# A change to a kernel

A Trainium2 kernel in raw Bass. Each change is traced through the code before it is run; then its result is given, and at the end why.

## The inputs

From the reference program:

~~~python
D_MODEL = 1024
BATCH = 1
SEQ = 1024
DEPTH = 1
D_MIX = D_MODEL
SSM_WIDTH = D_MIX // 2
SSM_GROUP = 16
SSM_GROUPS = SSM_WIDTH // SSM_GROUP
SSM_STATE = 64
MLA_HEADS = 4
QK_NOPE = 128
QK_ROPE = 64
QK_DIM = QK_NOPE + QK_ROPE
V_HEAD = 128
MLA_WIDTH = MLA_HEADS * V_HEAD
Q_LORA = 256
KV_LORA = 128
PLE_DIM = 256
ROPE_THETA = 10000.0
Q_BLOCK = 128
LN_EPS = 1e-5
RMS_EPS = 1e-6
DT_MIN = 1e-3
DT_MAX = 1e-1
MAX_POS_OFFSET = 4096
DEEPNORM_ALPHA = (2 * DEPTH) ** 0.25
DEEPNORM_BETA = (8 * DEPTH) ** -0.25
IN_SPLITS = (SSM_WIDTH, SSM_WIDTH, Q_LORA, KV_LORA, QK_ROPE, MLA_WIDTH)
D_IN = sum(IN_SPLITS)
IN_SPLIT_POINTS = tuple(int(v) for v in np.cumsum(IN_SPLITS)[:-1])
GRID_W = 64
HEAD_DIM = 64
N_HEADS_DIL = 8
N_HEADS_NA = 8
WIDTH_DIL = N_HEADS_DIL * HEAD_DIM
WIDTH_NA = N_HEADS_NA * HEAD_DIM
DIL_PATTERNS = ((128, 1), (512, 4), (2048, 16))
QUERY_BLOCK = 64
NA_ROWS_MAX = 8
NA_COLS = 16
T5_BUCKETS = 32
T5_MAX_DISTANCE = 1024
D_FF = 2816
CONV_WIDTH = 3
def setup_inputs(seed=0):
    out = dict(first_inputs(seed))
    for name, value in second_inputs(seed + 1).items():
        if name != "x":
            out[name + "_2"] = value
    return out
def setup_inputs(seed=0):
    import zlib
    import numpy as np
    out = dict(_drawn_inputs(seed))
    spreads = {}
    factors = {'a_re': 64.0,
     'a_im': 64.0,
     'log_dt': 64.0,
     'b_re': 64.0,
     'b_im': 64.0,
     'c_re': 64.0,
     'c_im': 64.0,
     'b_glu': 8.0,
     'q_norm_g': 8.0,
     'kv_norm_g': 8.0,
     'g_mix_2': 8.0,
     'g_ffn_2': 3.758,
     'conv_b_2': 8.0,
     'g_final_2': 2.704}
    for name, (base, spread) in spreads.items():
        noise = np.random.default_rng([zlib.crc32(name.encode()), seed]).standard_normal(out[name].shape)
        drawn = base * np.exp(spread * noise) if base else spread * noise
        out[name] = __import__('jax').numpy.asarray(drawn.astype(out[name].dtype))
    for name, factor in factors.items():
        out[name] = (out[name] * factor).astype(out[name].dtype)
    return out
~~~

## The kernel

This version passes the check below. Parts that the changes do not touch are left out, as marked.

~~~python
import math
from contextlib import ExitStack
import numpy as np
import concourse.bass as bass
from concourse import mybir
F32 = mybir.dt.float32
I32 = mybir.dt.int32
F32R = mybir.dt.float32r
ALU = mybir.AluOpType
ACT = mybir.ActivationFunctionType
P = 128
SEQ = 1024
# ... lines 13 to 15 left out
PAGE = 1024
# ... lines 17 to 21 left out
GROUPS, GC, STATE = 32, 16, 64
PAIRS = GROUPS // 2
# ... lines 24 to 28 left out
N_UP = 22
# ... lines 30 to 43 left out
def program(nc, t, out):
    with ExitStack() as ctx:
        sems = {}
        def S(name):
            if name not in sems:
                sems[name] = ctx.enter_context(nc.semaphore(name))
            return sems[name]
# ... lines 51 to 53 left out
        def cols(a, b, parts=P):
            if b <= FRONT * PAGE:
                return front[0:parts, a:b]
            return back[0:parts, a - FRONT * PAGE:b - FRONT * PAGE]
# ... lines 58 to 60 left out
        ps = ctx.enter_context(nc.psum_tensor("ps", [P, 8, BANK], F32))
        def sb(name, cols, dt=F32):
            return ctx.enter_context(nc.sbuf_tensor(f"sb_{name}", [P, cols], dt))
        def page(a, n=1, off=0):
            return cols(a * PAGE + off, (a + n) * PAGE + off)
# ... lines 66 to 73 left out
        eps = sb("eps", 2)
# ... lines 75 to 80 left out
        ones_q = sb("ones_q", P)
        ones_kv = sb("ones_kv", P)
        ada_raw = sb("ada_raw", 48)
        pick = sb("pick", P)
# ... lines 85 to 91 left out
        XN = pages(4, FT)
        XS = pages(12, 4)
        SS = page(12, 4).rearrange("p (i q n) -> p i q n", i=2, q=PAIRS)
# ... lines 95 to 102 left out
        UU = page(28, 4).rearrange("p (g n) -> p g n", g=GROUPS)
# ... lines 104 to 106 left out
        TM = page(36, 4).rearrange("p (g n) -> p g n", g=GROUPS)
        CP = cols(40 * PAGE, 40 * PAGE + 2 * PAIRS * 144).rearrange("p (i q n) -> p i q n", i=2, q=PAIRS)
# ... lines 109 to 116 left out
        COS, SIN = page(48), page(49)
# ... lines 118 to 213 left out
        DVE_STEP = {n: i + 1 for i, n in enumerate((
# ... lines 215 to 278 left out
        def attention_dve(dve, A, bufs, items, per_turn, turns, scale, before):
            SBUF, PTB = bufs
            n, step, used = len(items), 0, 0
            for what in steps_of(items, per_turn, turns):
# ... lines 283 to 295 left out
                if i < n:
                    bias, w = items[i][1:3]
# ... lines 298 to 324 left out
        def attention_act(act, A, bufs, items, scale):
            SBUF, PTB = bufs
            n = len(items)
            for i in range(n + LAG):
                if i < n:
# ... lines 330 to 333 left out
                    act.activation(SBUF[i % NSB][:, 0:w], SBUF[i % NSB][:, 0:w], ACT.Exp,
                                   bias=stat[:, 4 + i % 4:5 + i % 4], scale=scale,
# ... lines 336 to 611 left out
        def tiles_to(N, k):
            names = list(NORMS)
            return sum(NORMS[x] for x in names[:names.index(N)]) + k
        def norms_to(N):
            return list(NORMS).index(N) + 1
# ... lines 617 to 621 left out
        def sum_tiles(pe, bank, ones_, x, start, stop):
            for j in range(4):
                mm = pe.matmul(ps[32 * j:32 * j + 32, bank, 0:256], ones_[:, 0:32], x[:, 256 * j:256 * j + 256],
                               start=start, stop=stop)
            return mm
        def spread_tiles(pe, x, bank=4):
# ... lines 628 to 631 left out
        def norm_pe(pe, N, kts, src, ones_, centered, T, ready=None, parts=FT):
# ... lines 633 to 640 left out
                pe.wait_ge(S("norm_square"), tiles_to(N, k + 1))
                sum_tiles(pe, 2, ones_, T[k % 2], k == 0, k == kts - 1).then_inc(S("norm_square_used"), 1)
            pe.wait_ge(S("norm_rstd"), norms_to(N))
            spread_tiles(pe, T[2][:, 256:512]).then_inc(S("norm_spread"), 1)
# ... lines 645 to 668 left out
                sum_tiles(pe, 0, ones[:], T[k % 2], False, k == FT - 1).then_inc(S("norm_square_used"), 1)
            pe.wait_ge(S("norm_rstd"), norms_to(N))
            spread_tiles(pe, T[2][:, 256:512]).then_inc(S("norm_spread"), 1)
# ... lines 672 to 680 left out
        def final_sum_pe(pe, h):
            pe.wait_ge(S("tile_added"), added_to("final", 3))
            pe.wait_ge(S("x4_ready"), 5 if h == 0 else 8)
            for m in range(-1, 4):
                if m >= 0:
                    pe.wait_ge(S("norm_square"), final_squares(h, m))
# ... lines 687 to 690 left out
            mm.then_inc(S("norm_square_used"), 1)
        def final_spread_pe(pe, h):
            pe.wait_ge(S("norm_rstd"), norms_to("final") + h)
# ... lines 694 to 697 left out
            mm.then_inc(S("norm_spread"), 1)
        def final_square_act(act, h, m):
            act.wait_ge(S("x4_ready"), 4 + 4 * h + m + 1)
            if h:
                act.wait_ge(S("norm_square_used"), final_summed(0))
            act.activation(FINAL_SQUARES[m], half_of(X4[:, 4 + m, :], h), ACT.Square).then_inc(S("norm_square"), 1)
        def final_root_act(act, h):
            act.wait_ge(S("norm_square_used"), final_summed(h))
            at = slice(64 * h, 64 * h + 64)
            act.activation(FINAL_STD[at, 0:256], ps[at, FINAL_SUM[h], 0:256], ACT.Sqrt, bias=eps[at, 1:2])\
                .then_inc(S("norm_std"), 1)
# ... lines 709 to 713 left out
        def final_rstd_dve(dve, h):
            dve.wait_ge(S("norm_std"), norms_to("final") + h)
            at = slice(64 * h, 64 * h + 64)
            dve.reciprocal(FINAL_STD[at, 0:256], FINAL_STD[at, 0:256]).then_inc(S("norm_rstd"), 1)
        def final_scale_dve(dve, h, k):
            dve.wait_ge(S("norm_spread"), norms_to("final") + h)
            x = half_of(X4[:, k, :], h).rearrange("p (j t) -> p j t", j=2)
            dve.scalar_tensor_tensor(x, x, V("g_final", k), FINAL_SPREAD[h], ALU.mult, ALU.mult)\
                .then_inc(S("norm_ready"), 1)
        def root_act(act, N, T, epscol):
            act.wait_ge(S("norm_square_used"), summed_to(N, FT - 1))
            act.activation(T[2][:, 256:512], ps[:, 0, 0:256], ACT.Sqrt, bias=eps[:, epscol:epscol + 1])\
                .then_inc(S("norm_std"), 1)
        def squares_act(act, N, kts, src, epscol, centered, T):
            for k in range(kts):
                if centered:
                    act.wait_ge(S("norm_centred"), centred_to(N, k + 1))
                if k >= 2:
                    act.wait_ge(S("norm_square_used"), tiles_to(N, k - 1))
                act.activation(T[k % 2], src(k), ACT.Square).then_inc(S("norm_square"), 1)
            act.wait_ge(S("norm_square_used"), tiles_to(N, kts))
            act.activation(T[2][:, 256:512], ps[:, 2, 0:256], ACT.Sqrt, bias=eps[:, epscol:epscol + 1])\
                .then_inc(S("norm_std"), 1)
        def norm_act(act, N, kts, src, dst, gain, bias, epscol, centered, T):
            squares_act(act, N, kts, src, epscol, centered, T)
            for k in range(kts):
                act.wait_ge(S("norm_scaled"), tiles_to(N, k + 1))
                if bias is None:
                    act.activation(dst(k), dst(k), ACT.Copy, scale=gain(k)).then_inc(S("norm_ready"), 1)
                else:
                    act.activation(dst(k), dst(k), ACT.Identity, scale=gain(k), bias=bias(k))\
                        .then_inc(S("norm_ready"), 1)
        def norm_dve(dve, N, kts, src, dst, centered, T):
            rstd_dve(dve, N, kts, src, centered, T)
            for k in range(kts):
                dve.tensor_tensor(quarters(dst(k)), quarters(src(k)), SPREAD, ALU.mult).then_inc(S("norm_scaled"), 1)
        def rstd_dve(dve, N, kts, src, centered, T, between=None):
# ... lines 751 to 759 left out
            dve.wait_ge(S("norm_std"), norms_to(N))
            dve.reciprocal(T[2][:, 256:512], T[2][:, 256:512]).then_inc(S("norm_rstd"), 1)
            dve.wait_ge(S("norm_spread"), norms_to(N))
# ... lines 763 to 768 left out
                   ("m", 6), ("l", 5), ("m", 7), ("l", 6), ("l", 7)]
        MIX_ACT = ["root", ("y", 0), "dist", "copy", ("y", 1), ("h", 0), ("y", 2), ("h", 1), ("y", 3), ("h", 2), ("y", 4),
                   ("h", 3), ("y", 5), ("h", 4), ("y", 6), ("h", 5), ("y", 7), ("h", 6), ("h", 7)]
        def scaled_to(what):
            return tiles_to("ln_1", 0) + [x for x in MIX_DVE if x[0] in "zm" and x[1:] != "ean"].index(what) + 1
        def y_ready(k, what="y"):
# ... lines 775 to 813 stand in the diff
                dve.tensor_tensor(x, x, LATENT, ALU.mult).then_inc(S("norm_scaled"), 1)
        TEMPS_1 = (page(24), page(25), page(26))
        PP_BANK = (4, 5, 6, 7, 0, 1, 4, 5, 0, 1, 2, 0, 1, 2, 3, 2)
        def pp_half(pe, s):
            m, nt = divmod(s, 2)
            for kt in range(2):
# ... lines 820 to 823 left out
        def embed_pe(pe):
# ... lines 825 to 830 left out
            sum_tiles(pe, 3, ones[:], X_SUM, True, False)
            pe.wait_ge(S("landed3"), 16)
            sum_tiles(pe, 3, ones[:], XN[:, 6, :], False, False)
            sum_tiles(pe, 3, ones[:], XN[:, 7, :], False, True).then_inc(S("norm_mean"), 1)
# ... lines 835 to 840 left out
            for k in range(FT):
                if k == 2:
                    pp_half(pe, 10)
                pe.wait_ge(S("norm_square"), k + 1)
                sum_tiles(pe, 3, ones[:], TEMPS_1[k % 2], k == 0, k == FT - 1).then_inc(S("norm_square_used"), 1)
            pe.wait_ge(S("pp_free"), 4)
            pp_half(pe, 11)
            pe.wait_ge(S("norm_rstd"), 1)
            spread_tiles(pe, TEMPS_1[2][:, 256:512]).then_inc(S("norm_spread"), 1)
# ... lines 850 to 852 left out
            pe.wait_ge(S("norm_std"), 1)
# ... lines 854 to 856 left out
        def embed_act(act):
# ... lines 858 to 868 left out
            for k in range(FT):
                act.wait_ge(S("norm_centred"), k + 1)
                if k >= 2:
                    act.wait_ge(S("norm_square_used"), k - 1)
                act.activation(TEMPS_1[k % 2], XN[:, k, :], ACT.Square).then_inc(S("norm_square"), 1)
            projected(8, 2, 4)
            act.wait_ge(S("norm_square_used"), FT)
            act.activation(TEMPS_1[2][:, 256:512], ps[:, 3, 0:256], ACT.Sqrt, bias=eps[:, 0:1]).then_inc(S("norm_std"), 1)
# ... lines 877 to 879 left out
            for k in range(FT):
                act.wait_ge(S("norm_scaled"), k + 1)
                act.activation(XN[:, k, :], XN[:, k, :], ACT.Identity, scale=V("ln_emb_g", k), bias=V("ln_emb_b", k))\
                    .then_inc(S("norm_ready"), 1)
# ... lines 884 to 887 left out
        def embed_dve(dve, link):
# ... lines 889 to 901 left out
                    .then_inc(S("norm_centred"), 1)
            dve.wait_ge(S("norm_std"), 1)
            dve.reciprocal(TEMPS_1[2][:, 256:512], TEMPS_1[2][:, 256:512]).then_inc(S("norm_rstd"), 1)
            dve.wait_ge(S("norm_spread"), 1)
            for k in range(FT):
# ... lines 907 to 913 stand in the diff
        B_WOUT = 37
        B_WPG = B_WOUT + 16
        B_V1 = B_WPG + 16
        B_QK1 = B_V1 + 4
        B_V2 = B_QK1 + 16
# ... lines 919 to 927 left out
        class Blocks:
            def __init__(self, base, first, order, tile0, sum0, dve, dve0, act, act0):
                self.base, self.first, self.order = base, first, order
                self.at = {x: i for i, x in enumerate(self.order)}
                self.tiles, self.sums, self.paired = tile0 + 2 * first, sum0, base == B_WOUT2
                self.dve = {x: dve0 + i + 1 for i, x in enumerate(dve)}
                self.act = {x: act0 + i + 1 for i, x in enumerate(act)}
# ... lines 935 to 1010 left out
        def _(sp):
# ... lines 1012 to 1143 left out
            for h in range(2):
                for k in range(FT):
                    sp.wait_ge(S("norm_ready"), tiles_to("final", 8 * h + k + 1))
# ... lines 1147 to 1155 left out
        def _(pool):
            def ada_sum(a):
# ... lines 1158 to 1163 left out
                for s, w in enumerate((512, 256)):
# ... lines 1165 to 1168 left out
            pool.memset(TM, 0.0).then_inc(S("pool_step"), 1)
            pool.wait_ge(S("act_step"), ACT_STEP["c_ready"])
            for a in range(8):
                ada_sum(a)
            pool.wait_ge(S("dve_step"), DVE_STEP["tables_built"])
            pool.wait_ge(S("x_in_dram"), 16)
            for a in range(8, 15):
                for s in range(2 * (a - 8), min(2 * (a - 7), STEP)):
                    pool.dma_start(UU[s * GC:(s + 1) * GC, :, :],
                                   x_dram.rearrange("(g c) t -> c g t", c=GC)[:, :, s * CHUNKS:(s + 1) * CHUNKS])\
                        .then_inc(S("u_landed"), 16)
                if a == 12:
                    pool.wait_ge(S("pool_step"), POOL_STEP["tm_zero"])
                    pool.wait_ge(S("dve_step"), DVE_STEP["g_skip"])
                    for s in range(STEP):
                        pool.dma_start(TM[s * GC:(s + 1) * GC, :, s * GC:P], GSB[0:GC, :, 0:P - s * GC])\
                            .then_inc(S("tm_landed"), 16)
                ada_sum(a)
# ... lines 1187 to 1197 stand in the diff
                pool.dma_start(y_dram.rearrange("(g c) t -> c g t", c=GC)[:, :, s * CHUNKS:(s + 1) * CHUNKS],
                               UU[s * GC:(s + 1) * GC, :, :]).then_inc(S("y_in_dram"), 16)
            pool.wait_ge(S("y_in_dram"), 16 * STEP)
            pool.dma_start(YF, y_dram.rearrange("(k p) t -> p k t", p=P)).then_inc(S("yf_landed"), 16)
            pool.memset(zero[:], 0.0).then_inc(S("pool_step"), 1)
            pool.wait_ge(S("pool_step"), POOL_STEP["zero"])
            pool.wait_ge(S("glu_used"), 4)
            for k in range(4):
                pool.tensor_tensor(MH[k], GS[:, k, :], zero[:, 0:1].to_broadcast((P, PAGE)), ALU.add)\
# ... lines 1207 to 1210 left out
            def split(b, i=0, per=0):
                n, more = nth(b), KINDS[b - B_WOUT:b - B_WOUT + per].count("split")
                pool.wait_ge(S(f"w_landed{b % RING}"), i * (16 * per // RING) + 16 * (b // RING + 1))
                if (n >= 2 or per) and b < B_DOWN:
                    if 0 <= b - B_MERGE - 2 * N_GATES < 2:
                        pool.wait_ge(S("tile_done"), GATES.all_done() - 4 + 2 * (b - B_MERGE - 2 * N_GATES))
                    elif B_UP <= b < B_UP + 2:
                        pool.wait_ge(S("tile_done"), OUT.all_done() - 1 + b - B_UP)
                    elif b == B_UP + 2:
                        pool.wait_ge(S("up_low_used"), 1)
                    elif b == B_UP + 3:
                        pass
                    elif not B_WPG + 6 <= b < B_V1:
                        pool.wait_ge(S("w_used"), i * more + (B_WOUT + whole(b) - (2 if b == B_WPG + 4 else 1)))
                elif B_DOWN <= b < B_DOWN + 2:
                    pool.wait_ge(S("tile_done"), UP.all_done() - 4 + 2 * (b - B_DOWN))
                elif b == B_DOWN + N_UP - 1:
                    pool.wait_ge(S("ffn_split"), N_UP + 8)
                elif b >= B_DOWN + 2:
# ... lines 1230 to 1233 left out
                elif B_UP <= b < B_UP + 4:
                    high, low = w_parts_up(b - B_UP)
                elif b < B_DOWN + N_UP - 1:
# ... lines 1237 to 1239 left out
                if not (B_WPG + 6 <= b < B_V1 or b == B_UP + 3):
                    pool.tensor_tensor(high, raw, zero[:, 0:1].to_broadcast((P, PAGE)), ALU.add)\
# ... lines 1242 to 1337 left out
        def _(act):
# ... lines 1339 to 1341 left out
            act.activation(csilu[:], VV("c"), ACT.Silu).then_inc(S("act_step"), 1)
            act.activation(sm(3), sm(2), ACT.Exp).then_inc(S("act_step"), 1)
            act.wait_ge(S("dve_step"), DVE_STEP["dt_are"])
            act.activation(sm(6), sm(4), ACT.Exp).then_inc(S("act_step"), 1)
            act.wait_ge(S("dve_step"), DVE_STEP["theta_reduced"])
            act.activation(sm(7), sm(5), ACT.Sin).then_inc(S("act_step"), 1)
            act.activation(sm(8), sm(5), ACT.Sin, scale=0.5).then_inc(S("act_step"), 1)
            act.wait_ge(S("eps_set"), 2)
            act.activation(stat[:, 0:1], eps[:, 0:1], ACT.Sqrt)
# ... lines 1351 to 1353 left out
            act.dma_start(dsk[0:GC, :], t["dsk"]).then_inc(S("consts_landed"), 16)
            act.dma_start(rope_c[:], t["rope_c"]).then_inc(S("consts_landed"), 16)
            embed_act(act)
            def z(tile, dst, func):
                act.wait_ge(S("z_tile"), tile + 1)
# ... lines 1359 to 1362 left out
                act.activation(dst, src, func).then_inc(S("z_free"), 1)
            def ada_read(a0, n):
                act.wait_ge(S("raw_used" if a0 else "w_used"), ada_given(a0 + n - 1))
                act.activation(ada_raw[:, a0:a0 + n], ps[:, 4, 0:n], ACT.Copy, scale=float(D)).then_inc(S("ada_read"), 1)
# ... lines 1367 to 1369 left out
            act.wait_ge(S("z_free"), 4)
# ... lines 1371 to 1374 left out
            for x in range(8):
                act.wait_ge(S("ssm_ps"), x + 1)
                act.activation(PW[:, 2 * x:2 * x + 2, :, :].rearrange("p q i n -> p (q i n)"),
                               ps[:, 5 + x % 2, :], ACT.Copy).then_inc(S("ssm_ps_read"), 1)
            for x in range(8, 16):
                r, odd = (x - 8) // 2, x % 2
                act.wait_ge(S("ssm_ps"), x + 1)
                act.activation(GSB[0:GC, 8 * r + odd:8 * r + 8:2, :],
                               ps[0:GC, 5 + x % 2, :].rearrange("p (g n) -> p g n", g=4), ACT.Copy)\
# ... lines 1384 to 1419 stand in the diff
            ada_read(0, 16)
            for kt in range(8):
                act.wait_ge(S("kv_tile"), 4 + kt + 1)
                act.activation(VT[:, kt, :], ps[:, kt % 4, :], ACT.Copy).then_inc(S("kv_free"), 1)
            act.wait_ge(S("y_in_dram"), 16 * STEP)
# ... lines 1425 to 1430 left out
            for m in range(4):
# ... lines 1432 to 1434 left out
                act.activation(page(20 + m % 2), two(2 * (m % 2)), ACT.Sigmoid, bias=V("b_glu", m))\
                    .then_inc(S("glu_sig"), 1)
            act.activation(na_sum[:, 0:1], eps[:, 0:1], ACT.Exp)
# ... lines 1438 to 1446 left out
            def pg_high(m):
                b = B_WPG + 2 * m
                act.wait_ge(S(f"w_landed{b % RING}"), 16 * (b // RING + 1))
                act.wait_ge(S("w_used"), B_WOUT + whole(b) - (2 if m < 5 else 1))
# ... lines 1451 to 1458 left out
            act.activation(stat[:, 0:1], eps[:, 0:1], ACT.Sqrt)
            squares_act(act, "ln_1", FT, lambda k: X2[:, k, :], 0, True, TEMPS_3)
            act.wait_ge(S("norm_scaled"), scaled_to(("z", 0)))
# ... lines 1462 to 1465 left out
            def biased(k):
                act.wait_ge(S("norm_scaled"), scaled_to(("z", k)))
                act.activation(HV[:, k, :], X2[:, k, :], ACT.Identity, bias=V("ln_b", k)).then_inc(S("norm_ready"), 1)
            def root_mix():
                act.wait_ge(S("mean_square"), 1)
                act.activation(TEMPS_3[2][:, 512:768], TEMPS_3[2][:, 512:768], ACT.Sqrt, bias=eps[:, 1:2])\
                    .then_inc(S("norm_std"), 1)
# ... lines 1473 to 1481 left out
            def mixed_high(k):
                act.wait_ge(S("norm_scaled"), scaled_to(("m", k)))
                act.activation(HH[k], X2[:, k, :], ACT.Identity, scale=gains[:, k:k + 1], bias=ada[:, k:k + 1])\
                    .then_inc(S("norm_ready"), 1)
# ... lines 1486 to 1490 left out
            for what in MIX_ACT:
# ... lines 1492 to 1495 left out
                elif what == "copy":
                    act.wait_ge(S("norm_spread"), norms_to("rms_mix"))
# ... lines 1498 to 1501 left out
            def qk_tiles(A, a0):
                for m in range(8):
                    act.wait_ge(S(f"{A}_qk_tile"), m + 1)
                    src = two(2 * (m % 2))
                    if m < 4 and A == "na":
                        act.activation(QN2[:, m, :].rearrange("p (m r c) -> p m r c", m=8, c=8), by_tile(src),
                                       ACT.Copy, scale=HD ** -0.5).then_inc(S("na_qk_free"), 1)
                    elif m < 4:
                        act.activation(DQ[:, m, :].rearrange("p (b r j) -> p b r j", b=8, r=4),
                                       src.rearrange("p (b j r) -> p b r j", b=8, r=4),
                                       ACT.Copy, scale=HD ** -0.5).then_inc(S("dil_qk_free"), 1)
# ... lines 1513 to 1646 left out
                act.wait_ge(S("norm_scaled"), tiles_to("rms_ffn", k + 1))
                act.activation(HH[k], HV2[:, k, :], ACT.Identity, scale=gains[:, 8 + k:9 + k], bias=ada[:, 24 + k:25 + k])\
                    .then_inc(S("h_high"), 1)
            for k in range(FT):
                act.activation(HV2[:, k, :], HV2[:, k, :], ACT.Identity, scale=gains[:, 8 + k:9 + k],
                               bias=ada[:, 24 + k:25 + k]).then_inc(S("norm_ready"), 1)
# ... lines 1653 to 1664 left out
            def centre(n, half, src):
                if n > 0:
                    act.wait_ge(S("ffn_ready"), n)
                act.activation(UPB[:, half, :], src, ACT.Identity, scale=one(conv, n + (2 + half) * N_UP),
                               bias=one(conv, n + (6 + half) * N_UP)).then_inc(S("block_act"), 1)
# ... lines 1670 to 1759 left out
        def _(dve):
# ... lines 1761 to 1792 left out
            dve.tensor_tensor(sm(4), sm(3), sm(0), ALU.mult).then_inc(S("dve_step"), 1)
            tt(sm(5), sm(3), sm(1), ALU.mult)
            reduce_angle(sm(5), sm(9))
            dve.sem_inc(S("dve_step"), 1)
            embed_dve(dve, link)
            dve.wait_ge(S("act_step"), ACT_STEP["sin_ready"])
            dve.wait_ge(S("act_step"), ACT_STEP["mag_ready"])
# ... lines 1800 to 1852 left out
            dve.sem_inc(S("dve_step"), 1)
            kre, kim = (sm(x).unsqueeze(2).to_broadcast((P, PAIRS, GC)) for x in (11, 12))
# ... lines 1855 to 1857 left out
            Q0, Q1 = by_step(CP[:, 0], 9), by_step(CP[:, 1], 9)
            tc = cols(28 * PAGE, 28 * PAGE + PAIRS * 144).rearrange("p (q s c) -> p q s c", q=PAIRS, c=GC)
# ... lines 1860 to 1866 left out
            dve.sem_inc(S("dve_step"), 1)
# ... lines 1868 to 1881 left out
            dve.sem_inc(S("dve_step"), 1)
            dve.wait_ge(S("ssm_ps_read"), 16)
            dve.wait_ge(S("consts_landed"), 64)
            dve.wait_ge(S("consts_landed"), 64)
            dg = cols(_bc, _bc + GROUPS * GC, GC).rearrange("p (g c) -> p g c", g=GROUPS)
            tt(dg, ident[0:GC, 0:GC].unsqueeze(1).to_broadcast((GC, GROUPS, GC)),
               dsk[0:GC, :].unsqueeze(2).to_broadcast((GC, GROUPS, GC)), ALU.mult)
            tt(GSB[0:GC, :, 0:GC], GSB[0:GC, :, 0:GC], dg, ALU.add)
            dve.sem_inc(S("dve_step"), 1)
# ... lines 1891 to 1896 stand in the diff
            tt(S0, S0, E0, ALU.mult)
            tt(S0, S0, T2, ALU.add)
            tt(T2, S1, E0, ALU.mult)
            tt(T2, T2, T1, ALU.subtract)
            for q in range(PAIRS):
                decay = sm(6)[:, q:q + 1].to_broadcast((P, CHUNKS))
                dve.tensor_tensor_scan(T1[:, q, :], decay, S0[:, q, :], 0.0, ALU.mult, ALU.add)\
                    .then_inc(S("scanned"), 1)
# ... lines 1905 to 1910 stand in the diff
            tt(S0[:, :, 1:], S1[:, :, n1], E1[:, :, n1], ALU.mult)
            tt(S0[:, :, 1:], T2[:, :, n1], S0[:, :, 1:], ALU.subtract)
            tt(T2[:, :, n1], S1[:, :, n1], E0[:, :, n1], ALU.mult)
            tt(S1[:, :, 1:], T2[:, :, n1], T1[:, :, n1], ALU.add)
# ... lines 1915 to 1920 stand in the diff
            dve.wait_ge(S("consts_landed"), 64)
            link(dve.tensor_scalar(COS, COS, rope_c[:, 0:1], None, ALU.mult))
            reduce_angle(COS, SIN)
            dve.sem_inc(S("dve_step"), 1)
            dve.wait_ge(S("act_step"), ACT_STEP["rope_sin"])
# ... lines 1926 to 1934 stand in the diff
            dve.wait_ge(S("kr_landed"), 64)
            dve.wait_ge(S("ssm_ps"), 32)
            tt(KROT, page(46), COS, ALU.mult)
            tt(page(46), page(47), SIN, ALU.mult)
            tt(KROT, KROT, page(46), ALU.add)
            for m in range(2):
                dve.wait_ge(S("qr_tile"), m + 1)
                for i in range(2):
                    h = slice(64 * i, 64 * i + 64)
                    tt(QR[h, 2 * m + i, :], two(4 * m)[h, :], COS[h, :], ALU.mult)
                tt(page(46), two(4 * m + 2), SIN, ALU.mult)
                dve.sem_inc(S("qr_free"), 1)
                for i in range(2):
                    h = slice(64 * i, 64 * i + 64)
                    tt(QR[h, 2 * m + i, :], QR[h, 2 * m + i, :], page(46)[h, :], ALU.add)
            dve.sem_inc(S("dve_step"), 1)
# ... lines 1951 to 1961 left out
            def last_gated(i):
                if i == 1:
                    gated(3)
                elif i == 2:
# ... lines 1966 to 2010 left out
            dve.wait_ge(S("norm_std"), norms_to("ln_1"))
            dve.reciprocal(rstd, rstd).then_inc(S("norm_rstd"), 1)
            dve.wait_ge(S("norm_rstd"), norms_to("ln_1"))
            tt(square, ps[:, 3, 0:256], rstd, ALU.mult)
            link(dve.tensor_copy(B_MEAN, ps[:, 3, 256:257]))
            def mean_square():
                dve.wait_ge(S("norm_square_used"), tiles_to("rms_mix", FT))
# ... lines 2018 to 2021 left out
            def rstd_mix():
                dve.wait_ge(S("norm_std"), norms_to("rms_mix"))
                dve.reciprocal(square, square).then_inc(S("norm_rstd"), 1)
# ... lines 2025 to 2035 left out
                dve.tensor_tensor(X2[:, k, :], HV[:, k, :], RSTD_MIX, ALU.mult).then_inc(S("norm_scaled"), 1)
# ... lines 2037 to 2222 left out
            low(H_FFN, lambda k: HV2[:, k, :], lambda k: dve.wait_ge(S("norm_ready"), tiles_to("rms_ffn", k + 1)))
# ... lines 2224 to 2315 left out
        def _(pe):
            def block_landed(b, q=None):
                pe.wait_ge(S(f"w_landed{b % RING}"), 16 * (b // RING + 1) if q is None else q * 16 + 16)
            def tile(bank, slot, rhs, kts=FT, at=0, start=True, stop=True, k0=0, step=P, give_back=False, ready=None,
                     between=None):
                for k in range(kts):
# ... lines 2322 to 2325 left out
                    for nt in range(2):
# ... lines 2327 to 2329 left out
                        if give_back and k == 0 and nt == 0:
                            mm.then_inc(S("w_used"), 1)
# ... lines 2332 to 2345 left out
            def products(bank, w_high, w_low, high, low, give_back=None, ready=None, between=None, step=None, columns={}):
                for k in range(FT):
# ... lines 2348 to 2353 left out
                    for n, (w_, x_) in enumerate(((w_high, high), (w_high, low), (w_low, high))):
# ... lines 2355 to 2366 left out
            def with_ada(tiles, base, a0, done, free, rhs, ready=None):
                for m in range(*tiles):
                    b = base + 2 * m
                    block_landed(b)
                    if m >= 2:
                        pe.wait_ge(S(free), m - 1)
                    tile(2 * (m % 2), b % RING, rhs, ready=ready if m == 0 else None, give_back=m > 0,
                         between=(lambda: ada_column(a0 + m - 1, "w_used")) if m else None).then_inc(S(done), 1)
            pe.wait_ge(S("ones_set"), 1)
            embed_pe(pe)
            pe.wait_ge(S("act_step"), ACT_STEP["c_ready"])
            pe.wait_ge(S("pp_free"), 7)
            xn = lambda k: XN[:, k, :]
            with_ada((0, 8), 0, 0, "z_tile", "z_free", xn,
                     lambda k: pe.wait_ge(S("norm_ready"), tiles_to("ln_emb", k + 1)))
            pe.wait_ge(S("dve_step"), DVE_STEP["w_table"])
            pe.wait_ge(S("consts_landed"), 64)
            for x in range(8):
                if x >= 2:
                    pe.wait_ge(S("ssm_ps_read"), x - 1)
# ... lines 2387 to 2389 left out
                mm.then_inc(S("ssm_ps"), 1)
            pe.wait_ge(S("dve_step"), DVE_STEP["cp_table"])
            for x in range(8, 16):
                pe.wait_ge(S("ssm_ps_read"), x - 1)
                r, odd = (x - 8) // 2, x % 2
                h = slice(64 * odd, 64 * odd + 64)
                for j in range(4):
                    q = 4 * r + j
                    for i in range(2):
                        mm = pe.matmul(ps[0:GC, 5 + x % 2, j * P:(j + 1) * P], KB[h, i, q, :],
# ... lines 2400 to 2405 stand in the diff
                q4, i = (x - 16) // 2, x % 2
                for j in range(4):
                    q = 4 * q4 + j
                    for g2 in range(2):
                        mm = pe.matmul(ps[64 * g2:64 * g2 + 64, 5 + x % 2, j * P:(j + 1) * P],
# ... lines 2411 to 2445 stand in the diff
                if m == 0:
                    ada_column(15, "w_used")
            for kt in range(8):
                if kt == 0:
                    pe.wait_ge(S("kv_free"), 4)
                if kt >= 4:
# ... lines 2452 to 2455 left out
            pe.sem_inc(S("w_used"), 1)
            pe.wait_ge(S("norm_ready"), tiles_to("q_norm", 2))
# ... lines 2458 to 2465 left out
            pe.sem_inc(S("w_used"), 1)
            block_landed(B_UQ + 1)
            pe.wait_ge(S("q_free"), 4)
            for m in range(2):
                if m == 1:
                    pe.wait_ge(S("ada_read"), 1)
                    pe.wait_ge(S("ssm_ps_read"), 32)
# ... lines 2473 to 2476 left out
            pe.sem_inc(S("w_used"), 1)
            pe.wait_ge(S("yg_ready"), 4)
            pe.wait_ge(S("qr_free"), 1)
            for m in range(4):
# ... lines 2481 to 2486 left out
                if m % 2:
                    pe.wait_ge(S("glu_tile"), m + 1)
                    pe.sem_inc(S("w_used"), 1)
            pe.wait_ge(S("dve_step"), DVE_STEP["rotary_ready"])
# ... lines 2491 to 2518 left out
            for k in range(FT):
                pe.wait_ge(S("u_split"), k + 1)
                for m in range(2):
                    for nt in range(2):
                        mm = pe.matmul(ps[:, 2 * m + nt, :], w_parts_1(B_WPG + 2 * m)[0][:, k * P:(k + 1) * P],
                                       UL[k][:, nt * BANK:(nt + 1) * BANK], start=False, stop=k == FT - 1)
                        if k == FT - 1 and m and nt == 0:
                            mm.then_inc(S("w_used"), 1)
# ... lines 2527 to 2542 left out
                pe.wait_ge(S("norm_square"), tiles_to("ln_1", k + 1))
                sum_tiles(pe, 2, ones[:], TEMPS_3[k % 2], k == 0, k == FT - 1)
                sum_tiles(pe, 3, SUM_G2[:, k, :], TEMPS_3[k % 2], k == 0, k == FT - 1).then_inc(S("norm_square_used"), 1)
# ... lines 2546 to 2548 left out
                    spread_tiles(pe, TEMPS_3[2][:, 256:512]).then_inc(S("norm_spread"), 1)
                sum_tiles(pe, 1, SUM_GB[:, k, :], X2[:, k, :], k == 0, k == FT - 1).then_inc(S("norm_square_used"), 1)
# ... lines 2551 to 2558 left out
            spread_tiles(pe, TEMPS_3[2][:, 512:768], 0).then_inc(S("norm_spread"), 1)
# ... lines 2560 to 2583 left out
                    tile3(2 * (m % 2), n % 2, "w_used" if m else None,
                          between=(lambda: ada_column(a0 + m - 1, "raw_used")) if m else None)\
# ... lines 2586 to 2626 left out
                pe.sem_inc(S("w_used"), 1)
# ... lines 2628 to 2646 left out
            def block_products(X, inputs, free):
                for s, (n, p) in enumerate(X.order):
# ... lines 2649 to 2665 left out
                    for k in range(4):
                        high, low = block_input(X, p, k)
                        for q, (at, x) in enumerate(((0, high), (0, low), (BANK, high))):
                            mm = pe.matmul(o, parts[:, at + k * P:at + (k + 1) * P], x,
                                           start=p in (1, 2, 5) and k == 0 and q == 0, stop=k == 3 and q == 2,
                                           skip_group_check=True)
# ... lines 2672 to 2678 left out
                    mm = tile3(2 * i, n % 2, "w_used")
# ... lines 2680 to 2683 left out
            pe.sem_inc(S("w_used"), 1)
# ... lines 2685 to 2706 left out
            pe.sem_inc(S("w_used"), 1)
# ... lines 2708 to 2717 left out
            for s, (n, p) in enumerate(OUT.order):
# ... lines 2719 to 2727 left out
                for k in range(4):
# ... lines 2729 to 2733 left out
                    for q, (at, x) in enumerate(((0, high), (0, low), (BANK, high))):
                        mm = pe.matmul(o, parts[:, at + k * P:at + (k + 1) * P], x,
                                       start=p in (1, 2, 5) and k == 0 and q == 0, stop=k == 3 and q == 2,
                                       skip_group_check=True)
# ... lines 2738 to 2760 left out
                pe.wait_ge(S("norm_scaled"), tiles_to("rms_ffn", FT))
# ... lines 2762 to 2765 left out
                products(4 + 2 * half, *w_parts_up(2 + half), HH, HL, "w_used").then_inc(S("tile_done"), 1)
# ... lines 2767 to 2807 left out
def kernel(**inputs):
# ... lines 2809 to 2817 left out
    def cols(v):
        return v.reshape(-1, P).T
# ... lines 2820 to 2897 left out
~~~

## The check

Each version is built for the chip and then run in the instruction-level simulator with its race detector on. The run must end, and the outputs must be finite and agree with the reference within bounds. A version can fail by a data race, a semaphore race, a deadlock, NaN or inf, wrong values, a read of memory that it has not written, or a refusal by the build. The simulator fills memory that was never written with NaN and refuses most reads of bytes that still belong to an earlier tile.

## Change 1, to the kernel above

~~~diff
--- before.py
+++ after.py
@@ -775,39 +775,42 @@
             return tiles_to("ln_1", 0) + [x for x in MIX_ACT if x[0] in "yh"].index((what, k)) + 1
         def squares_to(N, k):
             return tiles_to(N, k) - (FT if N in SUMMED else 0)
-        LATENT = ps[:, 0:4, 0:256]
+        LATENT = ps[:, 5:7, :].rearrange("p b (h t) -> p (b h) t", h=2)
         def latent(i):
             return (CKV, "kv_norm", V("kv_norm_g", 0)) if i == 0 else (CQ[:, i - 1, :], "q_norm", V("q_norm_g", i - 1))
         def latent_sums_pe(pe, i):
             pe.wait_ge(S("norm_square"), tiles_to("kv_norm", i + 1))
-            ones_ = ones_q if i else ones_kv
-            sum_tiles(pe, 7, ones_[:], TEMPS_2[i % 2], i < 2, i != 1).then_inc(S("norm_square_used"), 1)
+            ones_, at = ones_q if i else ones_kv, 256 if i else 0
+            for j in range(4):
+                mm = pe.matmul(ps[32 * j:32 * j + 32, 7, at:at + 256], ones_[:, 0:32],
+                               TEMPS_2[0][:, 256 * j:256 * j + 256], start=i < 2, stop=i != 1)
+            mm.then_inc(S("norm_square_used"), 1)
         def latent_spread_pe(pe, N):
             pe.wait_ge(S("norm_rstd"), norms_to(N))
             if N == "q_norm":
                 pe.wait_ge(S("norm_scaled"), tiles_to("kv_norm", 1))
             else:
-                pe.wait_ge(S("z_free"), 16)
+                pe.wait_ge(S("ssm_ps_read"), 24)
             for j in range(4):
                 at = slice(32 * j, 32 * j + 32)
-                mm = pe.matmul(ps[:, j, 0:256], pick[at, :], TEMPS_2[2][at, 256:512], start=True, stop=True)
+                mm = pe.matmul(LATENT[:, j, :], pick[at, :], LATENT_ROOT[N][at, :], start=True, stop=True)
             mm.then_inc(S("norm_spread"), 1)
         def latent_square_act(act, i):
-            if i == 2:
-                act.wait_ge(S("norm_square_used"), tiles_to("kv_norm", 1))
-            act.activation(TEMPS_2[i % 2], latent(i)[0], ACT.Square).then_inc(S("norm_square"), 1)
+            if i:
+                act.wait_ge(S("norm_square_used"), tiles_to("kv_norm", i))
+            act.activation(TEMPS_2[0], latent(i)[0], ACT.Square).then_inc(S("norm_square"), 1)
         def latent_root_act(act, N, i):
             act.wait_ge(S("norm_square_used"), tiles_to("kv_norm", i + 1))
-            if N == "q_norm":
-                act.wait_ge(S("norm_spread"), norms_to("kv_norm"))
-            act.activation(TEMPS_2[2][:, 256:512], ps[:, 7, 0:256], ACT.Sqrt, bias=eps[:, 1:2]).then_inc(S("norm_std"), 1)
+            at = 256 if i else 0
+            act.activation(LATENT_ROOT[N], ps[:, 7, at:at + 256], ACT.Sqrt, bias=eps[:, 1:2]).then_inc(S("norm_std"), 1)
         def latent_gain_act(act, i):
             x, _, gain = latent(i)
             act.wait_ge(S("norm_scaled"), tiles_to("kv_norm", i + 1))
             act.activation(x, x, ACT.Copy, scale=gain).then_inc(S("norm_ready"), 1)
+        def latent_rstd_dve(dve, N):
+            dve.wait_ge(S("norm_std"), norms_to(N))
+            dve.reciprocal(LATENT_ROOT[N], LATENT_ROOT[N]).then_inc(S("norm_rstd"), 1)
         def latent_dve(dve, N, tiles):
-            dve.wait_ge(S("norm_std"), norms_to(N))
-            dve.reciprocal(TEMPS_2[2][:, 256:512], TEMPS_2[2][:, 256:512]).then_inc(S("norm_rstd"), 1)
             dve.wait_ge(S("norm_spread"), norms_to(N))
             for i in tiles:
                 x = quarters(latent(i)[0])
@@ -907,7 +910,10 @@
                 dve.wait_ge(S("norm_centred"), k + 1)
                 dve.tensor_tensor(quarters(XN[:, k, :]), quarters(XN[:, k, :]), SPREAD, ALU.mult)\
                     .then_inc(S("norm_scaled"), 1)
-        TEMPS_2 = (page(45), page(46), cols(44 * PAGE + 512, 45 * PAGE))
+        TEMPS_2 = (cols(48 * PAGE + 512, 49 * PAGE + 512),)
+        LATENT_ROOT = {N: cols(49 * PAGE + 512 + 256 * i, 49 * PAGE + 768 + 256 * i)
+                       for i, N in enumerate(("kv_norm", "q_norm"))}
+        STATE_BANK = (5, 6, 2, 3)
         TEMPS_3 = (page(12), page(13), page(14))
         BLOCKS_WIN = 32
         B_UKV, B_UQ, B_GLU = 32, 33, 35
@@ -1187,11 +1193,10 @@
             pool.wait_ge(S("dve_step"), DVE_STEP["states_ready"])
             pool.dma_start(page(47).bitcast(I32), t["pos"].partition_broadcast(P)).then_inc(S("pos_landed"), 16)
             ada_sum(15)
-            pool.wait_ge(S("norm_ready"), tiles_to("q_norm", 2))
+            pool.wait_ge(S("dve_step"), DVE_STEP["cm_zero"])
             for half in range(2):
                 pool.dma_start(page(46)[64 * half:64 * half + 64, :], KR[0:64, :]).then_inc(S("kr_landed"), 16)
                 pool.dma_start(page(47)[64 * half:64 * half + 64, :], KR[64:128, :]).then_inc(S("kr_landed"), 16)
-            pool.wait_ge(S("dve_step"), DVE_STEP["cm_zero"])
             pool.dma_start(CM[:, SEQ - P:SEQ], t["causal"]).then_inc(S("cm_landed"), 16)
             pool.wait_ge(S("ssm_ps_read"), 32)
             for s in range(STEP):
@@ -1384,36 +1389,39 @@
                     .then_inc(S("ssm_ps_read"), 1)
             for tile in range(8, 12):
                 z(tile, CQ[:, tile - 8, :] if tile < 10 else (CKV if tile == 10 else KR), ACT.Copy)
+                if tile == 10:
+                    act.wait_ge(S("dve_step"), DVE_STEP["g_skip"])
+                    act.wait_ge(S("z_free"), 11)
+                    latent_square_act(act, 0)
             act.wait_ge(S("u_landed"), 16 * STEP)
             for x in range(16, 24):
                 q4, i = (x - 16) // 2, x % 2
                 act.wait_ge(S("ssm_ps"), x + 1)
                 act.activation(SS[:, i, 4 * q4:4 * q4 + 4, :].rearrange("p q n -> p (q n)"),
                                ps[:, 5 + x % 2, :], ACT.Copy).then_inc(S("ssm_ps_read"), 1)
+                if x == 16:
+                    latent_square_act(act, 1)
+                if x == 20:
+                    latent_square_act(act, 2)
+            latent_root_act(act, "kv_norm", 0)
+            latent_root_act(act, "q_norm", 2)
             act.wait_ge(S("tm_landed"), 16 * STEP)
             for tile in range(12, 16):
                 z(tile, GM[:, tile - 12, :], ACT.Silu)
-            act.wait_ge(S("dve_step"), DVE_STEP["states_ready"])
-            latent_square_act(act, 0)
-            latent_square_act(act, 1)
-            act.wait_ge(S("dve_step"), DVE_STEP["angle_reduced"])
-            act.activation(SIN, COS, ACT.Sin).then_inc(S("act_step"), 1)
-            act.activation(page(47), COS, ACT.Sin, scale=0.5).then_inc(S("act_step"), 1)
+                if tile == 14:
+                    latent_gain_act(act, 0)
+            latent_gain_act(act, 1)
+            latent_gain_act(act, 2)
             for x in range(24, 32):
                 r, odd = (x - 24) // 2, x % 2
                 act.wait_ge(S("ssm_ps"), x + 1)
                 act.activation(UU[:, 8 * r + odd:8 * r + 8:2, :],
-                               ps[:, 5 + x % 2, :].rearrange("p (g n) -> p g n", g=4), ACT.Copy)\
+                               ps[:, STATE_BANK[(x - 24) % 4], :].rearrange("p (g n) -> p g n", g=4), ACT.Copy)\
                     .then_inc(S("ssm_ps_read"), 1)
-                if x == 25:
-                    latent_root_act(act, "kv_norm", 0)
-                    latent_square_act(act, 2)
-                if x == 26:
-                    latent_gain_act(act, 0)
-                    latent_root_act(act, "q_norm", 2)
-                if x == 28:
-                    latent_gain_act(act, 1)
-                    latent_gain_act(act, 2)
+                if x == 27:
+                    act.wait_ge(S("dve_step"), DVE_STEP["angle_reduced"])
+                    act.activation(SIN, COS, ACT.Sin).then_inc(S("act_step"), 1)
+                    act.activation(page(47), COS, ACT.Sin, scale=0.5).then_inc(S("act_step"), 1)
             for m in range(4):
                 act.wait_ge(S("kv_tile"), m + 1)
                 act.activation(KN[:, m, :], two(2 * (m % 2)), ACT.Copy).then_inc(S("kv_free"), 1)
@@ -1891,6 +1899,7 @@
             T1 = page(32, 2).rearrange("p (q n) -> p q n", q=PAIRS)
             T2 = page(34, 2).rearrange("p (q n) -> p q n", q=PAIRS)
             dve.wait_ge(S("ssm_ps_read"), 24)
+            latent_rstd_dve(dve, "kv_norm")
             E0, E1, S0, S1 = EE[:, 0], EE[:, 1], SS[:, 0], SS[:, 1]
             tt(T1, S0, E1, ALU.mult)
             tt(T2, S1, E1, ALU.mult)
@@ -1905,6 +1914,8 @@
                 dve.tensor_tensor_scan(S1[:, q, :], decay, T2[:, q, :], 0.0, ALU.mult, ALU.add)\
                     .then_inc(S("scanned"), 1)
             dve.wait_ge(S("scanned"), 2 * PAIRS)
+            latent_rstd_dve(dve, "q_norm")
+            latent_dve(dve, "kv_norm", (0,))
             n1 = slice(0, CHUNKS - 1)
             tt(T2[:, :, n1], T1[:, :, n1], E0[:, :, n1], ALU.mult)
             tt(T1[:, :, n1], T1[:, :, n1], E1[:, :, n1], ALU.mult)
@@ -1915,6 +1926,7 @@
             link(dve.memset(S0[:, :, 0:1], 0.0))
             link(dve.memset(S1[:, :, 0:1], 0.0))
             dve.sem_inc(S("dve_step"), 1)
+            latent_dve(dve, "q_norm", (1, 2))
             pos_i = page(47).bitcast(I32)
             dve.wait_ge(S("pos_landed"), 16)
             link(dve.tensor_copy(COS, pos_i))
@@ -1926,9 +1938,6 @@
             link(dve.tensor_scalar(SIN, SIN, rope_c[:, 1:2], None, ALU.mult))
             tt(COS, page(47), page(47), ALU.mult)
             link(dve.tensor_scalar(COS, COS, -2.0, 1.0, ALU.mult, ALU.add))
-            latent_dve(dve, "kv_norm", (0,))
-            latent_dve(dve, "q_norm", (1, 2))
-            dve.wait_ge(S("norm_ready"), tiles_to("q_norm", 2))
             link(dve.memset(CM, 0.0))
             dve.sem_inc(S("dve_step"), 1)
             link(dve.memset(QR, 0.0))
@@ -2400,6 +2409,7 @@
                                        CP[h, i, q, 0:P], start=i == 0, stop=i == 1)
                 mm.then_inc(S("ssm_ps"), 1)
             with_ada((8, 12), 0, 0, "z_tile", "z_free", xn)
+            latent_sums_pe(pe, 0)
             pe.wait_ge(S("u_landed"), 16 * STEP)
             for x in range(16, 24):
                 pe.wait_ge(S("ssm_ps_read"), x - 1)
@@ -2411,35 +2421,45 @@
                                        PW[:, q, i, 64 * g2:64 * g2 + 64], UU[:, 2 * q + g2, :],
                                        start=True, stop=True)
                 mm.then_inc(S("ssm_ps"), 1)
-            with_ada((12, 16), 0, 0, "z_tile", "z_free", xn)
+                if x == 19:
+                    latent_sums_pe(pe, 1)
+            latent_sums_pe(pe, 2)
+            with_ada((12, 14), 0, 0, "z_tile", "z_free", xn)
+            latent_spread_pe(pe, "kv_norm")
+            with_ada((14, 15), 0, 0, "z_tile", "z_free", xn)
+            latent_spread_pe(pe, "q_norm")
+            with_ada((15, 16), 0, 0, "z_tile", "z_free", xn)
             pe.wait_ge(S("dve_step"), DVE_STEP["states_ready"])
             pe.wait_ge(S("tm_landed"), 16 * STEP)
-            for x in range(24, 32):
-                pe.wait_ge(S("ssm_ps_read"), x - 1)
-                r, odd = (x - 24) // 2, x % 2
-                h = slice(64 * odd, 64 * odd + 64)
+            pe.wait_ge(S("norm_scaled"), tiles_to("q_norm", 2))
+            for r in range(4):
+                if r == 1:
+                    pe.wait_ge(S("z_free"), 16)
+                elif r >= 2:
+                    pe.wait_ge(S("ssm_ps_read"), 22 + 2 * r)
+                def state(j, odd):
+                    return ps[:, STATE_BANK[2 * (r % 2) + odd], j * P:(j + 1) * P]
                 for j in range(4):
-                    q = 4 * r + j
-                    o = ps[:, 5 + x % 2, j * P:(j + 1) * P]
-                    mm = pe.matmul(o, TM[:, 2 * q + odd, :], UU[:, 2 * q + odd, :], start=True, stop=False)
-                    if x == 24 and j == 0:
-                        mm.then_inc(S("w_used"), 1)
+                    for odd in range(2):
+                        g = 8 * r + 2 * j + odd
+                        mm = pe.matmul(state(j, odd), TM[:, g, :], UU[:, g, :], start=j == 0, stop=False,
+                                       skip_group_check=True)
+                        if r == 0 and j == 0 and odd == 0:
+                            mm.then_inc(S("w_used"), 1)
+                for j in range(4):
                     for i in range(2):
-                        mm = pe.matmul(o, CP[h, i, q, GC:GC + P], SS[h, i, q, :], start=False, stop=i == 1)
-                mm.then_inc(S("ssm_ps"), 1)
-                if x == 25:
-                    latent_sums_pe(pe, 0)
-                if x == 26:
-                    latent_spread_pe(pe, "kv_norm")
-                    latent_sums_pe(pe, 1)
-                    latent_sums_pe(pe, 2)
-                if x == 28:
-                    latent_spread_pe(pe, "q_norm")
-            pe.wait_ge(S("norm_scaled"), tiles_to("q_norm", 2))
+                        for odd in range(2):
+                            h, q = slice(64 * odd, 64 * odd + 64), 4 * r + j
+                            mm = pe.matmul(state(j, odd), CP[h, i, q, GC:GC + P], SS[h, i, q, :], start=False,
+                                           stop=j == 3 and i == 1, skip_group_check=True)
+                            if j == 3 and i == 1:
+                                mm.then_inc(S("ssm_ps"), 1)
             pe.wait_ge(S("norm_ready"), tiles_to("kv_norm", 1))
             b = B_UKV
             block_landed(B_UKV)
             for m in range(4):
+                if m == 1:
+                    pe.wait_ge(S("ssm_ps_read"), 32)
                 if m >= 2:
                     pe.wait_ge(S("kv_free"), m - 1)
                 tile(2 * (m % 2), b % RING, lambda k: CKV, kts=1, at=m * P).then_inc(S("kv_tile"), 1)
~~~

### Trace

1. Hunks in order.
- H1: `LATENT` moves from banks 0-3 to banks 5-6, four quarters of 256 columns. kv sums go to bank 7 columns 0:256, q sums to 256:512. There is one square buffer `TEMPS_2[0]`. Roots go to `LATENT_ROOT[N]`. The spread waits `ssm_ps_read` 24. The q root loses its `norm_spread` wait. `latent_rstd_dve` is split off.
- H2: `TEMPS_2`, `LATENT_ROOT` in pages 48-49; `STATE_BANK = (5, 6, 2, 3)`.
- H3: Pool's KR copies into pages 46/47 wait `cm_zero`.
- H4: ACT squares, roots and gains move earlier; the Sin pair moves to x = 27.
- H5-H8: DVE reciprocals and scales move earlier; `norm_ready` wait before `memset(CM)` removed.
- H9-H10: PE sums and spreads move earlier; the state loop is rebuilt over four banks; tile m = 1 waits `ssm_ps_read` 32.

2. Addresses, PAGE = 1024. `TEMPS_2[0]` is columns 49664:50688, kv root 50688:50944, q root 50944:51200. These are disjoint, but they overlay `COS` (49152:50176) and `SIN` (50176:51200). Earlier tenants of pages 48-49 are in lines left out; square 0 waits `g_skip`. Is the overlay ordered? DVE writes `COS` after `latent_dve(dve, "q_norm", (1, 2))`, which waited `norm_spread` for q. That increment sits on the last q spread matmul, and matmuls complete in program order, so all sums and spreads have finished. ACT's write of `SIN` waits `angle_reduced`, later still.

3. Square buffer. With t0 = `tiles_to("kv_norm", 0)`: square 0 waits `z_free` 11 (CKV written by tile 10, CQ by tiles 8-9). Square 1 waits `norm_square_used` t0+1, square 2 waits t0+2, and sums i wait `norm_square` t0+i+1. Each overwrite follows the sum that read the buffer.

4. Bank 7 bits. Sums 0 start, columns 0:256. Sums 1 start, columns 256:512: this clears bits, not data, so the kv sums survive. Sums 2 accumulate on the bits sums 1 set.

5. Bank 7 collision: can root kv (waits only t0+1) read while sums 2 write? ACT reaches root kv after `act.wait_ge(S("ssm_ps"), x + 1)` for x = 23, value 24. PE issues `latent_sums_pe(pe, 2)` after the x loop, so after the matmul that gives `ssm_ps` 24. The ACT chain is: wait 24, copy x = 23, root kv reading `ps[:, 7, 0:256]`. The PE chain is: x = 23 matmuls, wait `norm_square` t0+3 (given by square 2 after x = 20, long met), four matmuls into `ps[32j:32j+32, 7, 256:512]`.
Root kv's own wait is `tiles_to("kv_norm", 1)` = t0+1. The highest `norm_square_used` value ACT has waited for is t0+2, at square 2. The value t0+3, which sums 2 give, is waited for only in root q, which comes after root kv. So ACT does not wait for sums 2.
In the other direction, PE would need `norm_std` or `norm_rstd` of kv before sums 2. The first such wait is in `latent_spread_pe(pe, "kv_norm")`, after sums 2. In the old code that spread stood before sums 1 and 2 and supplied the order; the move removed it.
The columns are disjoint, the bank and all four quadrants are shared. The Trainium skill, "PSUM — Partial Sum Buffer", states that a TensorE write and a ScalarE read in one bank and quadrant collide even at different addresses, so guarding goes by bank. Both accesses are released by the same x = 23 event. This is an unordered bank conflict.

6. Root q waits t0+3, after all bank 7 writes. The removed `norm_spread` wait guarded a shared root buffer, now two buffers. `norm_std` increments stay in the order kv, q on one queue.

7. Spread matmuls. j = 0, 1 write bank 5 and j = 2, 3 write bank 6, with `pick[at, :]` at partitions 32j, so four row tiles. The same page of the Trainium skill states that two TensorE writes from different row tiles of one tiling mode into one bank and quadrant raise a collision. Rows 0 and 32 write bank 5 back to back on all 128 partitions with no wait between; the old code gave each j its own bank. This is a second conflict, reached after step 5. The spread waits `ssm_ps_read` 24 before touching banks 5-6, and the q spread waits `norm_scaled` t0+1, so the cross-engine order holds.

8. Deadlock check. ACT after copy 16 needs sums 0, issued before the x loop. PE after x = 19 needs square 1, issued after copy 16. Square 2 (after copy 20) needs sums 1, done before x = 20. DVE's kv reciprocal follows `ssm_ps_read` 24 and the kv root. PE's kv spread follows tiles 12-13; tile 12 waits `z_free` 11, tile 13 waits 12, both given. Tile 14 waits `z_free` 13: ACT's z(12) follows both roots and `tm_landed`. The q spread needs DVE's kv scale, which needs only the kv spread. ACT's gain 0 after z(14) needs that scale. Tile 15 waits `z_free` 14. Gains 1-2 need DVE's q scales, which need the q spread. No cycle in these lines.

9. State loop. PE waits `norm_scaled` for q, so DVE is done with banks 5-6. r = 0 uses banks 5, 6; r = 1 uses 2, 3 after `z_free` 16; r = 2 waits `ssm_ps_read` 26 (copies 24, 25); r = 3 waits 28 (copies 26, 27). Per bank only j = 0 starts; j = 1-3 find clear bits in disjoint columns and overwrite; the CP matmuls add. CP matmuls alternate row halves 0 and 64 into different banks, and each bank sees one half. Two increments per r give `ssm_ps` 25 to 32. Copy x reads `STATE_BANK[(x - 24) % 4]` and writes groups 8r+odd, the groups only that bank's TM matmuls read. Tile m = 0 writes banks 0-1, after `z_free` 16; m = 1 writes banks 2-3 after `ssm_ps_read` 32. These agree.

10. Pool and CM. `cm_zero` follows DVE's `tt(COS, page(47), page(47), ...)` and `rope_sin`, so page 47 is free for KR. The address of `CM` is left out, so the effect of the removed `norm_ready` wait is not traceable; ACT's gains now precede the Sin pair that DVE waits for, which keeps the order. The operands are legal: DVE's scale has one PSUM input, and each matmul output lies inside one bank.

11. Weighing. Step 5 shows root kv's read of bank 7 and sums 2's write of bank 7 with no semaphore path either way on any schedule. Step 7 shows a later row-tile conflict in banks 5-6. No cycle, wrong accumulation or unwritten read was found. Both findings fall under a data race with a PSUM bank conflict, and the bank 7 pair is met first. The forecast is a race report; a pass needs both conflicts to go unflagged.

Verdict before the run: it fails with a data race (chance of passing: 22 in 100).

### Result

The version failed with a data race.

~~~text
PsumBankConflict: PSUM bank conflict (core 0): Activation READ(ps) and the earlier PE WRITE(ps) both use PSUM bank 7, partitions 0-31, and nothing orders them: the earlier instruction is PE instruction #456 and engine Activation is only synchronized with PE instructions through #455.
Prior Instruction I-8687 :  PE Matmult wait:S[norm_square]>=11 out=[dt.float32@ps_set+3840:[[4096, 32], [1, 256]]] in=[dt.float32@back_set+37376:[[38912, 128], [1, 256]], dt.float32@sb_ones_q_set:[[128, 128], [1, 32]]] start_tensor_calc=False stop_tensor_calc=True tile_size=(128, 32) tile_position=(0, 0) 
Current Instruction I-2707 : ACT Activation wait:S[norm_square_used]>=9 out=[dt.float32@back_set+38400:[[38912, 128], [1, 256]]] in=[dt.float32@ps_set+3584:[[4096, 128], [1, 256]], dt.float32@sb_eps_set+1:[[2, 128], [1, 1]], 1, 0] func=ActivationFunctionType.Sqrt  update:S[norm_std]++1
~~~

## Trying a fix

Step 5: kv root I-2707 waits `norm_square_used` 9 (t0+1); I-8687, the first matmul of sums 2 (`norm_square` 11), writes bank 7. ACT knows PE only through #455, not #456. The root must await t0+3. Step 7's row tiles need a completion wait too.

~~~diff
--- before.py
+++ after.py
@@ -792,5 +792,8 @@
             else:
                 pe.wait_ge(S("ssm_ps_read"), 24)
-            for j in range(4):
+            for j in (0, 2, 1, 3):
+                if j == 1:
+                    mm.then_inc(S("latent_half"), 1)
+                    pe.wait_ge(S("latent_half"), 2 if N == "q_norm" else 1)
                 at = slice(32 * j, 32 * j + 32)
                 mm = pe.matmul(LATENT[:, j, :], pick[at, :], LATENT_ROOT[N][at, :], start=True, stop=True)
@@ -801,5 +804,5 @@
             act.activation(TEMPS_2[0], latent(i)[0], ACT.Square).then_inc(S("norm_square"), 1)
         def latent_root_act(act, N, i):
-            act.wait_ge(S("norm_square_used"), tiles_to("kv_norm", i + 1))
+            act.wait_ge(S("norm_square_used"), tiles_to("kv_norm", 3))
             at = 256 if i else 0
             act.activation(LATENT_ROOT[N], ps[:, 7, at:at + 256], ACT.Sqrt, bias=eps[:, 1:2]).then_inc(S("norm_std"), 1)
~~~

Both roots now follow all three sums. Square 2 precedes the kv root on ACT and sums 2 need no root, so no cycle arises. Each spread writes banks 5 and 6 once, waits for both matmuls, then writes them again from other row tiles. The new risks are one more semaphore and PE waiting on its own count. A fault in the overlays on pages 48-49, whose earlier uses are left out, may still be hidden. Chance of passing: 74 in 100.

The patched version passed the check.

The patched version was not run on a chip. Both parts add real order: the kv root's read of bank 7 now follows sums 2, and each bank's second row tile follows the first. Given up are a kv root that may run before sums 2 and a spread without a pause. The root's new wait orders the reported pair. No run had that wait without the `latent_half` hunk, so whether the check needs the hunk is unproven.

## Why change 1 failed

The rule is in the Trainium skill, "PSUM — Partial Sum Buffer": two engines that access one bank and quadrant at the same time collide, even at disjoint columns. On a chip the run can raise a collision error and read wrong sums.

In the kernel before the change, `latent_spread_pe(pe, "kv_norm")` with its `norm_rstd` wait stood before sums 1 and 2, so the kv root's read had ended before they wrote.

The trace in hindsight. Step 5 decided it: it named the pair, the bank and the missing wait. One clause of step 8 is false: DVE's kv scale does not need "only the kv spread", since it stands after `latent_rstd_dve(dve, "q_norm")` and so also after the q root. The q root comes before z(12) on ACT and needs no spread, so no cycle follows. The doubt in step 11, whether the bank 7 pair is flagged, is settled. Step 7's second conflict, row tiles writing banks 5 and 6 back to back, was not reported in the failing run; the patched version does not have it. Steps 2 and 10 rested on left-out lines (earlier tenants of pages 48-49, the address of `CM`).

To carry over. When two sums are packed into different columns of one PSUM bank and their reads, writes or waits move, check that each ScalarE or VectorE access is ordered, directly or through a chain of waits, against every matmul into that bank and quadrant, not only the one that wrote its columns.
